# A change to a kernel

A Trainium2 kernel in Tile. Each change is traced through the code before it is run; then its result is given, and at the end why.

## The inputs

From the reference program:

~~~python
D_MODEL = 1024
BATCH = 1
SEQ = 256
DEPTH = 2
D_FF = 2816
GDN_HEADS = 8
GDN_DK = 128
GDN_DV = 128
CONV_K = 4
CHUNK = 64
MLA_HEADS = 8
Q_LORA = 384
KV_LORA = 256
QK_NOPE = 128
QK_ROPE = 64
V_HEAD = 128
ROPE_THETA = 10000.0
Q_BLOCK = 128
EPS = 1e-6
N_MOD = 9
GDN_QK = GDN_HEADS * GDN_DK
GDN_V = GDN_HEADS * GDN_DV
GDN_CONV_C = 2 * GDN_QK + GDN_V
MLA_QK = QK_NOPE + QK_ROPE
IN_SIZES = (GDN_CONV_C, GDN_V, GDN_HEADS, GDN_HEADS, Q_LORA, KV_LORA, QK_ROPE, D_MODEL, D_MODEL)
N_IN = GDN_CONV_C + GDN_V + 2 * GDN_HEADS + Q_LORA + KV_LORA + QK_ROPE + 2 * D_MODEL
GRID_W = 64
CTX_LEN = 256
N_MIXERS = 3
SSD_D_INNER = 2 * D_MODEL
SSD_HEAD_DIM = 64
SSD_N_HEADS = SSD_D_INNER // SSD_HEAD_DIM
SSD_N_GROUPS = 4
SSD_D_STATE = 128
SSD_CONV_W = 5
SSD_CHUNK = 128
SSD_GN = SSD_N_GROUPS * SSD_D_STATE
SSD_CONV_DIM = SSD_D_INNER + 2 * SSD_GN
SSD_IN_DIM = SSD_D_INNER + SSD_CONV_DIM + 2 * SSD_N_HEADS
POOL_WINDOWS = (2, 4, 8, 16)
POOL_GROUPS = 4
HY_ORDER = 2
def setup_inputs(seed=0):
    out = dict(first_inputs(seed))
    for name, value in second_inputs(seed + 1).items():
        if name != "x":
            out[name + "_2"] = value
    return out
def setup_inputs(seed=0):
    import zlib
    import numpy as np
    out = dict(_drawn_inputs(seed))
    spreads = {}
    factors = {'ada_b': 2.724,
     'mla_q_lat_gain': 8.0,
     'mla_kv_lat_gain': 4.514,
     'mla_q_norm': 8.0,
     'mla_k_norm': 8.0,
     'ctx_2': 3.927,
     'c_ctx_2': 3.368,
     'ssd_conv_b_2': 8.0,
     'ssd_d_2': 6.351,
     'ssd_norm_g_2': 13.66,
     'pool_b_2': 33.154,
     'pool_scale_2': 7.406}
    for name, (base, spread) in spreads.items():
        noise = np.random.default_rng([zlib.crc32(name.encode()), seed]).standard_normal(out[name].shape)
        drawn = base * np.exp(spread * noise) if base else spread * noise
        out[name] = __import__('jax').numpy.asarray(drawn.astype(out[name].dtype))
    for name, factor in factors.items():
        out[name] = (out[name] * factor).astype(out[name].dtype)
    return out
~~~

## The kernel

This version passes the check below. Parts that the changes do not touch are left out, as marked.

~~~python
import math
from contextlib import ExitStack
import numpy as np
import concourse.bass as bass
import concourse.tile as tile
from concourse import mybir
from concourse._compat import with_exitstack
F32 = mybir.dt.float32
R32 = mybir.dt.float32r
I32 = mybir.dt.int32
AF = mybir.ActivationFunctionType
ALU = mybir.AluOpType
AX = mybir.AxisListType
PSUM = bass.MemoryType.PSUM
P = 128
D = 1024
S = 256
NT = 2
FF = 2816
KD = D // P
EPS = 1e-6
CI = {}
def const_array():
# ... lines 24 to 31 left out
    blocks.append(("freq", np.broadcast_to((np.float32(10000.0) ** (-np.arange(half, dtype=np.float32) / half))[None], (P, half))))
    at = 0
    for n, a in blocks:
        CI[n] = (at, a.shape[1])
        at += a.shape[1]
    return np.concatenate([np.asarray(a, np.float32) for _, a in blocks], 1)
def pool_array():
    rows, cols = S // 64, 64
    def box(n, w):
        pos = np.arange(n)
        hi = np.minimum(pos + (w - w // 2), n)
        lo = np.maximum(pos - w // 2, 0)
        k = np.arange(n)[None]
        return ((k >= lo[:, None]) & (k < hi[:, None])).astype(np.float64), (hi - lo).astype(np.float64)
    out = np.zeros((4, S, S), np.float32)
    for g, w in enumerate((2, 4, 8, 16)):
        br, cr = box(rows, w)
        bc, cc = box(cols, w)
        q = np.kron(br / cr[:, None], bc / cc[:, None]) - np.eye(S)
        out[g] = q.T
    return out
CONSTS = const_array()
POOLQ = pool_array()
@with_exitstack
def block_kernel(ctx, tc, A, out, stop=None, skip=()):
    nc = tc.nc
# ... lines 58 to 66 stand in the diff
    acp = ctx.enter_context(tc.tile_pool(name="acp", bufs=1))
# ... lines 68 to 74 stand in the diff
        return f"{s}_{names[0]}"
    def ps():
        return psp.tile([P, 512], F32, tag="ps", name=nm("ps"))
    def mmb():
        return psp.tile([P, 512], F32, tag="mm", name=nm("mm"))
    def pg(dt=F32):
        return pgp.tile([P, 512], dt, tag="pg", name=nm("pg"))
    def small(n, dt=F32, tag="sm", bufs=None):
        return smp.tile([P, n], dt, tag=f"{tag}{n}", name=nm(tag), **({"bufs": bufs} if bufs else {}))
    load = nc.sync.dma_start
    con = cst.tile([P, CONSTS.shape[1]], F32, name="con")
    load(con, A["consts"])
# ... lines 87 to 90 left out
    xres = cst.tile([P, NT, D], F32, name="xres")
    def x(t, h):
        return xres[:, t, h * 512:(h + 1) * 512]
    def rows_T(dst_name, srcs):
        n = sum(a.shape[0] for a in srcs)
        st = pg()
        at = 0
        for a in srcs:
            load(st[at:at + a.shape[0], 0:P], a)
            at += a.shape[0]
# ... lines 101 to 105 left out
    def bcast_row(name, ap):
        t = cst.tile([P, ap.shape[-1]], F32, name=name)
        load(t, ap.partition_broadcast(P))
# ... lines 109 to 117 left out
    load(xres, A["x"][0].rearrange("(t p) d -> p t d", p=P))
# ... lines 119 to 123 left out
        return ap.rearrange("p (h d) -> p h d", d=P)
    def h8(ap):
        return ap.rearrange("p (h d) -> p h d", d=64)
    def bc(ap, d=P):
        return ap.unsqueeze(2).to_broadcast([P, ap.shape[1], d])
    def bcm(ap, n):
# ... lines 130 to 143 stand in the diff
        V.scalar_tensor_tensor(out=e, in0=xin, scalar=-1.0, in1=xin, op0=ALU.mult, op1=ALU.min)
        ACT.activation(e, e, AF.Exp)
        V.tensor_scalar(out=z, in0=e, scalar1=2.0, scalar2=None, op0=ALU.add)
        V.reciprocal(z, z)
        V.tensor_mul(z, z, e)
        V.tensor_mul(z2, z, z)
        V.tensor_scalar(out=q, in0=z2, scalar1=2.0 / 17, scalar2=2.0 / 15, op0=ALU.mult, op1=ALU.add)
        for d in (13, 11, 9, 7, 5, 3):
            V.tensor_mul(q, q, z2)
            V.tensor_scalar(out=q, in0=q, scalar1=2.0 / d, scalar2=None, op0=ALU.add)
        V.tensor_mul(q, q, z2)
        V.scalar_tensor_tensor(out=q, in0=q, scalar=2.0, in1=z, op0=ALU.add, op1=ALU.mult)
        V.scalar_tensor_tensor(out=o, in0=xin, scalar=0.0, in1=q, op0=ALU.max, op1=ALU.add)
    def T4(o, src):
        for sl in SL[0:src.shape[1] // P]:
            T.transpose(o[:, sl], src[:, sl], ident)
    def split(src):
        n = src.shape[1]
        hi, lo = pg(R32), pg(R32)
        ACT.copy(hi[:, 0:n], src)
        V.tensor_sub(lo[:, 0:n], src, hi[:, 0:n])
        return hi, lo
    def blocks_T(src):
        n = src.shape[1]
        q = ps()
        T4(q, src)
        hi, lo = split(q[:, 0:n])
        return [(hi[:, sl], lo[:, sl]) for sl in SL[0:n // P]]
    background = []
    pending = []
    def defer(n, fn):
        pending.append([n, fn])
    def flush():
        while pending:
            pending.pop(0)[1]()
    def tick():
        due = []
        for e in pending:
            e[0] -= 1
            if e[0] <= 0:
                due.append(e)
        for e in due:
            pending.remove(e)
            e[1]()
        if background:
            try:
                next(background[0])
            except StopIteration:
                background.pop(0)
    def need(gen):
        while gen in background:
            try:
# ... lines 196 to 215 stand in the diff
        T.matmul(o, sh, ml, start=False, stop=False)
        T.matmul(o, sl, mh, start=False, stop=last)
    class Unit:
        def __init__(self, w_ap, mm, both=False, done=None):
            self.w, self.mm, self.both, self.done = w_ap, mm, both, done
    def tok_units(src, w_ap, dst, done=None):
        cw = int(np.prod(w_ap.shape[1:]))
        kt = w_ap.shape[0] // P
        per = max(1, 1024 // cw)
        out_ = []
        for k0 in range(0, kt, per):
            n = min(per, kt - k0)
            def mm(t, ws, k0=k0):
                d = dst(t)
                for i, (wh, wl) in enumerate(ws):
                    k = k0 + i
                    sh, sl = src(k, t)
                    for c0 in range(0, cw, 512):
                        c1 = min(cw, c0 + 512)
                        mm3(d[c0 // 512][:, 0:c1 - c0], sh, sl, wh[:, c0:c1], wl[:, c0:c1], k == 0, k == kt - 1)
            out_.append(Unit(w_ap[k0 * P:(k0 + n) * P], mm, done=done if k0 + n == kt else None))
        return out_
    def feat_units(hT, w_ap, done):
        acc = []
        def mm(k0, ws):
            if not acc:
                acc.extend(mmb() for _ in range(4))
            for i, (wh, wl) in enumerate(ws):
                k = k0 + i
                for m in range(4):
                    mm3(acc[m][:, 0:S], wh[:, SL[m]], wl[:, SL[m]], hT.hi[:, k, :], hT.lo[:, k, :], k == 0, k == KD - 1)
# ... lines 247 to 270 stand in the diff
                pass
    def merge(core, fill, per):
        debt = 0.0
        for _ in core:
            debt += per
            while debt >= 1:
                debt -= 1
# ... lines 278 to 284 stand in the diff
            self.parts = parts
            self.gen = self.work()
        def sums(self, v):
            w_l = A["ada_w" if self.b == 0 else "ada_w_2"][self.l]
            self.acc = []
            for i, _ in enumerate(self.conds):
                if i == 0:
                    a = acp.tile([P, D], F32, tag="acc", name=nm("acc"))
                    self.acc.append([(a[:, h * 512:(h + 1) * 512]) for h in range(2)])
                    whole = a
                else:
                    self.acc.append([pg(), pg()])
# ... lines 297 to 310 stand in the diff
            for j in range(KD):
                T.matmul(q[:, j:j + 1], self.acc[i][j // 4][:, SL[j % 4]], ones[:, 0:1], start=True, stop=True)
            o = small(KD, tag=tag, bufs=4)
            V.tensor_add(o, q[:, 0:KD], adab[self.b, self.l][:, v * KD:(v + 1) * KD])
            return o
        def rows(self, i, v):
            o = gtp.tile([P, D], F32, tag="gate", name=nm("gate"))
            for h in range(2):
                q, br = ps(), pg()
                load(br[0:1, :], A["ada_b" if self.b == 0 else "ada_b_2"][self.l:self.l + 1, v * D + h * 512:v * D + (h + 1) * 512])
                T.matmul(q, ones, self.acc[i][h], start=True, stop=False)
                T.matmul(q, ones[0:1, :], br[0:1, :], start=False, stop=True)
                V.tensor_scalar(out=o[:, h * 512:(h + 1) * 512], in0=q, scalar1=self.mul, scalar2=self.add, op0=ALU.mult, op1=ALU.add)
            return o
        def work(self):
            v = 3 * self.s
            n = range(len(self.conds))
            if 0 in self.parts:
                yield from self.sums(v)
                self.sh = [self.cols(i, v, "msh") for i in n]
                yield
            if 1 in self.parts:
                yield from self.sums(v + 1)
                for i in n:
                    c = self.cols(i, v + 1, "msc")
                    V.scalar_tensor_tensor(out=c, in0=c, scalar=1.0, in1=gain[self.b, self.l, self.s], op0=ALU.add, op1=ALU.mult)
                    self.sc.append(c)
# ... lines 338 to 348 stand in the diff
            self.xs, self.m, self.i = xs, m, i
            self.hi = None
            self.xn = {}
        def a(self, t):
            ss, r = small(2, tag="ss"), small(1, tag="rstd")
            for h in range(2):
# ... lines 355 to 357 left out
            rsqrt(r, ss[:, 0:1], 1.0 / D, EPS, 1)
            for h in range(2):
                xn = pg()
                V.tensor_scalar(out=xn, in0=self.xs(t, h), scalar1=r, scalar2=None, op0=ALU.mult)
                self.xn[t, h] = xn
        def feat(self, t, h):
            q = ps()
            T4(q, self.xn.pop((t, h)))
            f = pg()
# ... lines 367 to 373 stand in the diff
                self.hi = hTp.tile([P, KD, S], R32, tag="hTh", name=nm("hTh"))
                self.lo = hTp.tile([P, KD, S], R32, tag="hTl", name=nm("hTl"))
            for h in range(2):
                f = h4(self.feat(t, h))
                hv = self.hi[:, h * 4:h * 4 + 4, t * P:(t + 1) * P]
                ACT.copy(hv, f)
                V.tensor_sub(self.lo[:, h * 4:h * 4 + 4, t * P:(t + 1) * P], f, hv)
        def __call__(self, k, t):
            return self.hi[:, k, t * P:(t + 1) * P], self.lo[:, k, t * P:(t + 1) * P]
    def ending(acc, xs, m, nxt, i=0):
        def done(t):
            gate = m.has("gate", i)
            for h in range(2):
                tmp = pg()
                V.tensor_mul(tmp, acc[t][h], gate[:, h * 512:(h + 1) * 512])
                V.tensor_add(xs(t, h), xs(t, h), tmp)
            nxt.a(t)
            defer(LAG, lambda: nxt.b(t))
        return done
    class Lazy(dict):
        def __init__(self, n):
            self.n = n
        def __missing__(self, t):
            self[t] = [mmb() for _ in range(self.n)]
            return self[t]
    def ffn(hT, w1, w3, w2, ending_of):
        gT = {}
        us = []
        for c0 in range(0, FF, 512):
            cw = min(512, FF - c0)
# ... lines 404 to 415 left out
        acc = Lazy(2)
# ... lines 417 to 419 left out
    def first_constants():
# ... lines 421 to 425 left out
        V.tensor_scalar(out=nega, in0=nega, scalar1=-1.0, scalar2=None, op0=ALU.mult)
# ... lines 427 to 440 left out
        c1, c2 = 6.28125, 0.0019350051879882812
# ... lines 442 to 465 left out
    def token_mix(hT, l, ending_of):
# ... lines 467 to 471 left out
        def small_units():
            us = []
            for i, (c0, cw) in enumerate(((4096, 512), (4608, 208))):
                q = Lazy(1)
                def done(t, i=i, cw=cw, q=q):
                    sm[t, i] = pg()
                    ACT.copy(sm[t, i][:, 0:cw], q[t][0][:, 0:cw])
                    if i == 1:
                        gates(t)
# ... lines 481 to 535 left out
        def qkv_units(hg, out_):
            us = []
            for part in range(3):
                def done(acc, part=part):
                    pages = [pg(), pg()]
                    for m in range(4):
                        ft = part * 8 + hg * 4 + m
                        o = pages[m // 2][:, (m % 2) * S:(m % 2 + 1) * S]
                        ACT.activation(o, acc[m], AF.Copy, scale=conv(3, ft))
                        for j in (2, 1, 0):
                            d = 3 - j
                            V.scalar_tensor_tensor(out=o[:, d:], in0=acc[m][:, 0:S - d], scalar=conv(j, ft), in1=o[:, d:],
                                                   op0=ALU.mult, op1=ALU.add)
                        if m % 2:
                            ACT.activation(pages[m // 2], pages[m // 2], AF.Silu)
                    out_[part] = pages
# ... lines 552 to 554 left out
        def gdn(hg, qkv):
# ... lines 556 to 708 left out
        def onorm(t, src, rqt, hg_=None):
# ... lines 710 to 715 left out
            ss, rs = small(4, tag="oss"), small(4, tag="ors")
            V.tensor_reduce(out=ss, in_=h4(sq), op=ALU.add, axis=AX.X)
            rsqrt(rs, ss, 1.0 / P, EPS, 4)
            V.tensor_mul(h4(o), h4(o), bc(rs))
            og.setdefault(t, []).append(o)
        zs, aT = {}, {}
        def z_units():
            us = []
            for c in range(2):
                q = Lazy(1)
                def done(t, c=c, q=q):
                    zs[t, c] = pg()
                    ACT.activation(zs[t, c], q[t][0], AF.Silu)
                    G.tensor_mul(h4(zs[t, c]), h4(zs[t, c]), bcm(gmisc["ogain"][:, l * P:(l + 1) * P], 4))
                us += tok_units(hT, w[:, 3072 + c * 512:3072 + (c + 1) * 512], q.__getitem__, done)
            return us
        def gated(c):
            for t in range(NT):
                z = zs[t, c]
                V.tensor_mul(z, z, og[t][c])
                for j, b in enumerate(blocks_T(z)):
                    aT[c * 4 + j, t] = b
                yield
        lt = lambda n: (lambda k, t: tuple(a[:, SL[k]] for a in lat[n, t]))
        bT = {}
        def up_units(i, up):
            wq = A["mla_w_q_up"][l][:, i * 768:(i + 1) * 768].rearrange("k (h c) -> k h c", c=192)
            wk = A["mla_w_kv_up"][l][:, i * 1024:(i + 1) * 1024].rearrange("k (h c) -> k h c", c=256)
            us = []
            for nme, src, ap in (("k", "k", wk[:, :, 0:P]), ("q", "q", wq[:, :, 0:P]), ("r", "q", wq[:, :, P:192]), ("v", "k", wk[:, :, P:256])):
                q = Lazy(1)
                def done(t, nme=nme, q=q):
                    up[nme, t] = q[t][0]
                    if nme == "k":
                        k_part(i, t, up)
                    elif nme == "r":
                        q_part(i, t, up)
                    elif nme == "v":
                        up["vt", t] = pg()
                        ACT.copy(up["vt", t], q[t][0])
                us += tok_units(lt(src), ap, q.__getitem__, done)
            return us
        def k_part(i, t, up):
            ss, rs, sq = small(4, tag="kss"), small(4, tag="krs"), pg()
            krr, ss2 = lat["pe", t]
            kps = up["k", t]
            ACT.activation(sq, kps, AF.Square)
            V.tensor_reduce(out=ss, in_=h4(sq), op=ALU.add, axis=AX.X)
            V.tensor_scalar(out=ss, in0=ss, scalar1=ss2, scalar2=None, op0=ALU.add)
# ... lines 765 to 768 left out
            V.tensor_mul(h8(ko[:, 0:S]), bcm(krr, 4), bc(rs, 64))
            def later():
                q = ps()
                T4(q, kn)
                up["kT", t] = pg()
                ACT.activation(up["kT", t], q, AF.Copy, scale=gm[:, 102:103])
                q = ps()
                T4(q, ko[:, 0:S])
                kr = pg()
                up["krT", t] = (kr[:, 0:S], kr[:, S:2 * S])
                G.memset(kr[64:128, 0:S], 0.0)
                G.memset(kr[0:64, S:2 * S], 0.0)
                V.tensor_copy(kr[0:64, 0:S], q[0:64, 0:S])
# ... lines 782 to 809 left out
        def attend(i, up):
            sc = 192 ** -0.5
            for t in range(NT):
                nk = t + 1
                n = nk * P
                groups = [[0, 1, 2, 3]] if nk == 1 else [[0, 1], [2, 3]]
                pr = []
                for hs in groups:
                    q = ps()
                    for s_, h in enumerate(hs):
                        for kb in range(nk):
                            o = q[:, s_ * n + kb * P:s_ * n + (kb + 1) * P]
                            T.matmul(o, up["qT", t][:, SL[h]], up["kT", kb][:, SL[h]], start=True, stop=False)
                            T.matmul(o, up["qrT", t][:, SL[h // 2]], up["krT", kb][h % 2][:, SL[h // 2]], start=False, stop=kb != t)
                            if kb == t:
                                T.matmul(o, ident, C("neg"), start=False, stop=True)
                    nh = len(hs)
                    mx, sm_ = small(nh, tag="mx"), small(nh, tag="sume")
                    p_ = pg()
                    pr.append(p_)
                    V.tensor_reduce(out=mx, in_=q[:, 0:nh * n].rearrange("p (h d) -> p h d", d=n), op=ALU.max, axis=AX.X)
                    V.tensor_scalar(out=mx, in0=mx, scalar1=-sc, scalar2=None, op0=ALU.mult)
                    for s_ in range(nh):
                        ACT.activation(p_[:, s_ * n:(s_ + 1) * n], q[:, s_ * n:(s_ + 1) * n], AF.Exp, bias=mx[:, s_:s_ + 1], scale=sc,
                                       accum_out=sm_[:, s_:s_ + 1])
                    V.reciprocal(sm_, sm_)
                    pv = p_[:, 0:nh * n].rearrange("p (h d) -> p h d", d=n)
                    V.tensor_mul(pv, pv, bc(sm_, n))
                    yield
                pT = {}
                for kb in range(nk):
                    q = ps()
                    for h in range(4):
                        gi_, s_ = (0, h) if nk == 1 else divmod(h, 2)
                        T.transpose(q[:, SL[h]], pr[gi_][:, s_ * n + kb * P:s_ * n + (kb + 1) * P], ident)
                    pT[kb] = pg()
                    V.tensor_copy(pT[kb], q)
                    yield
                q = ps()
                for sl in SL:
                    for kb in range(nk):
                        T.matmul(q[:, sl], up["vt", kb][:, sl], pT[kb][:, sl], start=kb == 0, stop=kb == nk - 1)
                hi, lo = split(q)
                for h, sl in enumerate(SL):
                    bT[i * 4 + h, t] = (hi[:, sl], lo[:, sl])
                yield
# ... lines 856 to 862 left out
        def a_units():
            us = []
            for c in range(2):
# ... lines 866 to 868 left out
                def mul(t, q, c=c):
                    V.tensor_mul(ya[t, c], ya[t, c], q)
                us += gate_units(c, 4816, keep)
                us += branch_units(c, aT, A["w_branch_a"], mul)
            return us
        def b_gate_units():
            us = []
            for c in range(2):
# ... lines 877 to 879 left out
                us += gate_units(c, 5840, keep)
            return us
        def b_units():
            us = []
            for c in range(2):
                def mul(t, q, c=c):
                    V.tensor_mul(gb_[t, c], gb_[t, c], q)
                    V.tensor_add(gb_[t, c], gb_[t, c], ya[t, c])
                    def later():
                        for j, b in enumerate(blocks_T(gb_[t, c])):
                            yT[c * 4 + j, t] = b
                    defer(2, later)
                us += branch_units(c, bT, A["w_branch_b"], mul)
            return us
        run(stream(small_units()))
        qkv0, qkv1 = {}, {}
        la = latents()
# ... lines 897 to 923 stand in the diff
    HS = 32
    sc_ = {}
    def second_constants():
        sc_["conv"] = rows_T("sconv", [A["ssd_conv_w_2"][0].rearrange("j (k p) -> (j k) p", p=P)])
        sc_["misc"] = rows_T("smisc", [r128(A["ssd_conv_b_2"][0]), r128(A["ssd_norm_g_2"][0])])
        sc_["dtb"] = bcast_row("sdtb", A["ssd_dt_bias_2"][0].rearrange("d h -> (d h)"))
        sc_["dsk"] = bcast_row("sdsk", A["ssd_d_2"][0])
        n = bcast_row("snega", A["ssd_a_log_2"][0].rearrange("d h -> (d h)"))
# ... lines 932 to 938 stand in the diff
            for m in range(4):
                ft = ft0 + m
                cw = lambda j: sc_["conv"][:, j * 24 + ft:j * 24 + ft + 1]
                o = pages[m // 2][:, (m % 2) * S:(m % 2 + 1) * S]
                ACT.activation(o, acc[m], AF.Identity, scale=cw(2), bias=sc_["misc"][:, ft:ft + 1])
                for j in (0, 1):
                    d = 2 - j
                    V.scalar_tensor_tensor(out=o[:, d:], in0=acc[m][:, 0:S - d], scalar=cw(j), in1=o[:, d:], op0=ALU.mult, op1=ALU.add)
                for j in (3, 4):
                    d = j - 2
                    V.scalar_tensor_tensor(out=o[:, 0:S - d], in0=acc[m][:, d:], scalar=cw(j), in1=o[:, 0:S - d], op0=ALU.mult, op1=ALU.add)
                if m % 2:
                    ACT.activation(pages[m // 2], pages[m // 2], AF.Silu)
            out_.extend(pages)
        return feat_units(hT, sw[:, c0:c0 + 512], done)
    def to_tok(pages, t):
        q = ps()
        for h in range(4):
            T.transpose(q[:, SL[h]], at2(pages, h, t), ident)
        return q
    class Dt:
        def __init__(self, hT):
            self.dt, self.dA, self.ex, self.dx = {}, {}, {}, {}
            q = Lazy(1)
            self.units = tok_units(hT, sw[:, 5120:5184], q.__getitem__, lambda t: self.make(t, q[t][0]))
        def make(self, t, q):
            xa = small(64, tag="sxa", bufs=1)
# ... lines 966 to 989 left out
    def ssd_ctx(hT):
# ... lines 991 to 994 left out
        xT = [[] for _ in range(4)]
        us = [stream(conv_units(hT, 2048 + g * 512, g * 4, xT[g])) for g in range(4)]
        def core(g):
            if g == 0:
                for t in range(NT):
                    Bt[t] = pg()
                    V.tensor_copy(Bt[t], to_tok(BT, t))
                    yield
            xt = {}
            for t in range(NT):
                xt[t] = pg()
                ACT.copy(xt[t], to_tok(xT[g], t))
                yield
            for d in range(2):
                st = {}
                for t in range(NT):
                    e = dt.ended(xt[t], d, t, g)
                    st[t] = ps()
                    T.matmul(st[t], Bt[t][:, SL[g]], e, start=True, stop=True)
                    yield
                f, s_ = (0, 1) if d == 0 else (1, 0)
                h0 = pg()
                ACT.copy(h0, st[f])
                load(sc_["hctx"][d * 4 + g], dt.decayed(h0, d, s_, g, st[s_]))
                yield
        run(us[0])
# ... lines 1021 to 1027 stand in the diff
        BT, CT, Bt, cbm = [], [], {}, {}
        xT = [[] for _ in range(4)]
        z = {}
        def z_units(g):
            q = Lazy(1)
            def done(t):
                z[g, t] = pg()
                ACT.activation(z[g, t], q[t][0], AF.Silu)
            return tok_units(hT, sw[:, g * 512:(g + 1) * 512], q.__getitem__, done)
        fills = [stream(conv_units(hT, 2048 + g * 512, g * 4, xT[g]) + z_units(g)) for g in range(4)]
        run(stream(dt.units))
        run(stream(conv_units(hT, 4096, 16, BT) + conv_units(hT, 4608, 20, CT)))
        def shared():
            for t in range(NT):
                Bt[t] = pg()
                ACT.copy(Bt[t], to_tok(BT, t))
                q = ps()
                for g in range(4):
                    T.matmul(q[:, SL[g]], at2(BT, g, t), at2(CT, g, t), start=True, stop=True)
                for d in range(2):
                    cbm[d, t] = pg()
                    V.tensor_mul(h4(cbm[d, t]), h4(q), bcm(C("le" if d == 0 else "ge"), 4))
                yield
        y = {}
        def core(g):
# ... lines 1053 to 1076 left out
            for t in range(NT):
                yq = ps()
                for i in range(2):
                    W = {}
                    for d in range(2):
# ... lines 1082 to 1088 left out
                        for j in range(4):
                            V.scalar_tensor_tensor(out=W[d][:, SL[j]], in0=W[d][:, SL[j]], scalar=dt.dt[t][:, h0 + j:h0 + j + 1],
                                                   in1=cbm[d, t][:, SL[g]], op0=ALU.mult, op1=ALU.mult)
                        yield
                    for j in range(4):
                        hs = slice((i * 4 + j) * 64, (i * 4 + j + 1) * 64)
                        for d in range(2):
                            T.matmul(yq[:, hs], W[d][:, SL[j]], xt[t][:, hs], start=d == 0, stop=d == 1)
# ... lines 1097 to 1100 left out
                sq, ss, rs = pg(), small(1, tag="yss"), small(1, tag="yrs")
                ACT.activation(sq, yy, AF.Square, accum_out=ss)
                rsqrt(rs, ss, 1.0 / 512, EPS, 1)
                V.tensor_scalar(out=yy, in0=yy, scalar1=rs, scalar2=None, op0=ALU.mult)
                yield
        gT = {}
        def outs():
            for g in range(4):
                for t in range(NT):
                    q = ps()
                    T4(q, y[g, t])
                    hi, lo = pg(R32), pg(R32)
                    for j, sl in enumerate(SL):
                        ng = sc_["misc"][:, 24 + g * 4 + j:24 + g * 4 + j + 1]
                        ACT.activation(hi[:, sl], q[:, sl], AF.Copy, scale=ng)
# ... lines 1116 to 1129 stand in the diff
        acc = Lazy(2)
        merge(stream(tok_units(lambda k, t: gT[k, t], A["ssd_w_out_2"][0], acc.__getitem__, ending_of(acc))), o, 0.5)
        run(o)
    class PoolPrep(Prep):
        def b(self, t):
            for h in range(2):
                f = self.feat(t, h)
# ... lines 1137 to 1139 left out
                ACT.copy(u, q)
                self.xn["u", t, h] = u
    def pool_mix(prep, m, nxt):
        u = prep.xn
        acc = Lazy(2)
        rows = {}
        for h in range(2):
            pb, psc = pg(), pg()
            load(pb, A["pool_b_2"][0].rearrange("g d -> (g d)")[h * 512:(h + 1) * 512].partition_broadcast(P))
            load(psc, A["pool_scale_2"][0, h * 512:(h + 1) * 512].partition_broadcast(P))
            V.tensor_mul(psc, psc, m.has("gate", 0)[:, h * 512:(h + 1) * 512])
            rows[h] = (pb, psc)
        us = []
# ... lines 1153 to 1174 left out
    class Final:
        def a(self, t):
# ... lines 1177 to 1181 left out
            rsqrt(r, ss[:, 0:1], 1.0 / D, EPS, 1)
            for h in range(2):
                o, fg = pg(), pg()
                load(fg, A["final_g_2"][h * 512:(h + 1) * 512].partition_broadcast(P))
                V.scalar_tensor_tensor(out=o, in0=x(t, h), scalar=r, in1=fg, op0=ALU.mult, op1=ALU.mult)
                load(out[0, t * P:(t + 1) * P, h * 512:(h + 1) * 512], o)
        def b(self, t):
            pass
    class Stop(Final):
        def a(self, t):
            load(out[0, t * P:(t + 1) * P, :], xres[:, t, :])
# ... lines 1193 to 1197 left out
    if "second" not in skip:
        subs += [(1, 0, 0, 0.5, 0.0), (1, 0, 1, 1.0, 0.0), (1, 0, 2, 0.5, 0.0), (1, 1, 0, 0.5, 0.0)]
    if "third" not in skip:
        subs += [(1, 1, 1, 1.0, 0.0), (1, 1, 2, 0.5, 0.0)]
    subs = [s_ for s_ in subs if s_[0:3] not in skip]
    if stop is not None:
        subs = subs[0:[s_[0:3] for s_ in subs].index(stop) + 1]
# ... lines 1205 to 1211 stand in the diff
        for t in range(NT):
            for h in range(2):
                load(xc(t, h), A["ctx_2"][0, t * P:(t + 1) * P, h * 512:(h + 1) * 512])
        p0, p1 = Prep(xc, m0, 1), Prep(xc, m1, 1)
        for t in range(NT):
            p0.a(t)
            p0.b(t)
# ... lines 1219 to 1224 stand in the diff
        ssd_ctx(p1)
        flush()
    def prep_of(i):
        if i == len(subs):
            return Final() if stop is None else Stop()
        key = subs[i][0:3]
        return (PoolPrep if key == (1, 1, 1) else Prep)(x, mods[key])
# ... lines 1232 to 1237 left out
    for i, s_ in enumerate(subs):
        key = s_[0:3]
        m = mods[key]
        nxt = prep_of(i + 1)
        background.append(m.gen)
        if key == (1, 0, 1):
            g2 = Mods(1, 0, 1, 1.0, 0.0, parts=(2,))
            background.append(g2.gen)
            m = g2
        if i + 1 < len(subs):
            background.append(mods[subs[i + 1][0:3]].gen)
# ... lines 1249 to 1251 left out
        elif key == (1, 1, 1):
            pool_mix(cur, m, nxt)
        elif key[0] == 0 and key[2] == 1:
            token_mix(cur, key[1], end)
        elif key[0] == 0:
            n = "ffn1" if key[2] == 0 else "ffn2"
# ... lines 1258 to 1263 stand in the diff
def build(nc, shapes, stop=None, skip=()):
    A = {}
    for n, (shape, dt) in shapes.items():
        A[n] = nc.dram_tensor(n, shape, mybir.dt.from_np(np.dtype(dt)), kind="ExternalInput").ap()
    out = nc.dram_tensor("out_0_dram", (1, S, D), F32, kind="ExternalOutput").ap()
    with tile.TileContext(nc) as tc:
# ... lines 1270 to 1275 left out
def kernel(**inputs):
# ... lines 1277 to 1280 left out
    build(nc, {n: (a.shape, a.dtype) for n, a in arrays.items()})
    r = _run(nc, [arrays], core_ids=[0])
    return r.results[0]["out_0_dram"]
~~~

## The check

Each version is built for the chip and then run in the instruction-level simulator with its race detector on. The run must end, and the outputs must be finite and agree with the reference within bounds. A version can fail by a data race, a semaphore race, a deadlock, NaN or inf, wrong values, a read of memory that it has not written, or a refusal by the build. The simulator fills memory that was never written with NaN and refuses most reads of bytes that still belong to an earlier tile. Tile gives a tile its slot at its first write; tiles of one tag take their slots in the order in which the code first writes them, while other ready work may be reordered; a deadlock over slots is found when the kernel is built.

## Change 1, to the kernel above

~~~diff
--- before.py
+++ after.py
@@ -58,9 +58,9 @@
     V, G, T = nc.vector, nc.gpsimd, nc.tensor
     ACT = nc.scalar
     cst = ctx.enter_context(tc.tile_pool(name="cst", bufs=1))
-    rawp = ctx.enter_context(tc.tile_pool(name="rawp", bufs=6))
-    hip = ctx.enter_context(tc.tile_pool(name="hip", bufs=6))
-    lop = ctx.enter_context(tc.tile_pool(name="lop", bufs=6))
+    rawp = ctx.enter_context(tc.tile_pool(name="rawp", bufs=4))
+    hip = ctx.enter_context(tc.tile_pool(name="hip", bufs=7))
+    lop = ctx.enter_context(tc.tile_pool(name="lop", bufs=7))
     hTp = ctx.enter_context(tc.tile_pool(name="hTp", bufs=1))
     pgp = ctx.enter_context(tc.tile_pool(name="pgp", bufs=33))
     adp = ctx.enter_context(tc.tile_pool(name="adp", bufs=2))
@@ -68,7 +68,7 @@
     gtp = ctx.enter_context(tc.tile_pool(name="gtp", bufs=2))
     smp = ctx.enter_context(tc.tile_pool(name="smp", bufs=2))
     psp = ctx.enter_context(tc.tile_pool(name="psp", bufs=4, space=PSUM))
-    LAG = 3
+    LAG = 4
     names = [0]
     def nm(s):
         names[0] += 1
@@ -130,14 +130,17 @@
         return ap.unsqueeze(1).to_broadcast([P, n, ap.shape[1]])
     SL = [slice(h * P, (h + 1) * P) for h in range(4)]
     def rsqrt(out_, in_, scale, eps, n):
-        xe, y, t = small(n, tag="rx"), small(n, tag="ry"), small(n, tag="rt")
+        v, y, t = small(n, tag="rx"), small(n, tag="ry"), small(n, tag="rt")
         i = small(n, I32, tag="ri")
-        V.tensor_scalar(out=xe, in0=in_, scalar1=scale, scalar2=eps, op0=ALU.mult, op1=ALU.add)
-        V.tensor_scalar(out=i, in0=xe.bitcast(I32), scalar1=1, scalar2=None, op0=ALU.logical_shift_right)
-        V.tensor_scalar(out=y.bitcast(I32), in0=i, scalar1=-1, scalar2=0x5F3759DF, op0=ALU.mult, op1=ALU.add)
+        V.tensor_scalar(out=v, in0=in_, scalar1=-0.5 * scale, scalar2=-0.5 * eps, op0=ALU.mult, op1=ALU.add)
+        V.tensor_scalar(out=i, in0=v.bitcast(I32), scalar1=1, scalar2=None, op0=ALU.logical_shift_right)
+        V.tensor_scalar(out=y.bitcast(I32), in0=i, scalar1=-1, scalar2=0x5F3759DF - 0x400000 + 0x40000000, op0=ALU.mult, op1=ALU.add)
         for k in range(3):
-            V.tensor_mul(t, y, y)
-            V.scalar_tensor_tensor(out=t, in0=xe, scalar=-0.5, in1=t, op0=ALU.mult, op1=ALU.mult)
+            if n == 1:
+                V.scalar_tensor_tensor(out=t, in0=y, scalar=v, in1=y, op0=ALU.mult, op1=ALU.mult)
+            else:
+                V.tensor_mul(t, y, y)
+                V.tensor_mul(t, t, v)
             V.scalar_tensor_tensor(out=(out_ if k == 2 else y), in0=t, scalar=1.5, in1=y, op0=ALU.add, op1=ALU.mult)
     def softplus(o, xin, n):
         e, z, z2, q = (small(n, tag=f"sp{i}", bufs=1) for i in range(4))
@@ -196,20 +199,27 @@
                 next(background[0])
             except StopIteration:
                 background.pop(0)
+    last = {}
+    NOSYNC = mybir.DependencyInfo(mybir.DependencyClass.NoSync, mybir.DependencyReason.DATA)
+    def in_order(kind, ins):
+        ins = ins.ins
+        if kind in last:
+            tc.add_manual_dep(ins, last[kind].name, NOSYNC, reason="weights in order")
+        last[kind] = ins
     def load_unit(w_ap):
         n = w_ap.shape[0] // P
         cw = int(np.prod(w_ap.shape[1:]))
         raw = rawp.tile([P, 1024], F32, tag="raw", name=nm("raw"))
         if len(w_ap.shape) == 2:
-            load(raw[:, 0:n * cw].rearrange("p (k c) -> p k c", c=cw), w_ap.rearrange("(k p) c -> p k c", p=P))
+            in_order("dma", load(raw[:, 0:n * cw].rearrange("p (k c) -> p k c", c=cw), w_ap.rearrange("(k p) c -> p k c", p=P)))
         else:
             for i in range(n):
-                load(raw[:, i * cw:(i + 1) * cw].rearrange("p (h c) -> p h c", c=w_ap.shape[2]), w_ap[i * P:(i + 1) * P])
+                in_order("dma", load(raw[:, i * cw:(i + 1) * cw].rearrange("p (h c) -> p h c", c=w_ap.shape[2]), w_ap[i * P:(i + 1) * P]))
         hi = hip.tile([P, 1024], R32, tag="hi", name=nm("hi"))
         lo = lop.tile([P, 1024], R32, tag="lo", name=nm("lo"))
         m = n * cw
-        ACT.copy(hi[:, 0:m], raw[:, 0:m])
-        V.tensor_sub(lo[:, 0:m], raw[:, 0:m], hi[:, 0:m])
+        in_order("hi", ACT.copy(hi[:, 0:m], raw[:, 0:m]))
+        in_order("lo", V.tensor_sub(lo[:, 0:m], raw[:, 0:m], hi[:, 0:m]))
         return [(hi[:, i * cw:(i + 1) * cw], lo[:, i * cw:(i + 1) * cw]) for i in range(n)]
     def mm3(o, sh, sl, mh, ml, first, last):
         T.matmul(o, sh, mh, start=first, stop=False)
@@ -247,24 +257,33 @@
         us = [Unit(w_ap[k0 * P:(k0 + 2) * P], lambda t, ws, k0=k0: mm(k0, ws), both=True) for k0 in range(0, KD, 2)]
         us[-1].done = lambda t: done([a[:, 0:S] for a in acc])
         return us
+    pipe = []
+    def second():
+        u, ws = pipe.pop(0)
+        u.mm(1, ws)
+        if u.done:
+            u.done(1)
     def stream(units):
-        units = list(units)
-        ws = {}
-        for i in range(len(units) + LAG):
-            if i < len(units):
-                u = units[i]
-                ws[i] = load_unit(u.w)
-                if not u.both:
-                    u.mm(0, ws[i])
-                    if u.done:
-                        u.done(0)
-            if i >= LAG:
-                u = units[i - LAG]
-                u.mm(1, ws.pop(i - LAG))
+        for u in units:
+            ws = load_unit(u.w)
+            if not u.both:
+                u.mm(0, ws)
                 if u.done:
-                    u.done(1)
+                    u.done(0)
+            pipe.append((u, ws))
+            if len(pipe) > LAG:
+                second()
             tick()
             yield
+    def drain():
+        while pipe:
+            second()
+            tick()
+    def advance(gen, n=None):
+        for _ in range(LAG if n is None else n):
+            if next(gen, StopIteration) is StopIteration:
+                drain()
+                return
     def run(*gens):
         for g_ in gens:
             for _ in g_:
@@ -278,7 +297,8 @@
                 if next(fill, StopIteration) is StopIteration:
                     debt = -1e9
     class Mods:
-        def __init__(self, b, l, s, mul, add, conds=None, parts=(0, 1, 2)):
+        def __init__(self, b, l, s, mul, add, conds=None, parts=(0, 1, 2), quick=False):
+            self.quick = quick
             self.b, self.l, self.s, self.mul, self.add = b, l, s, mul, add
             self.conds = conds or [8 * b]
             self.sh, self.sc, self.gate = [], [], []
@@ -297,14 +317,22 @@
             for k in range(KD):
                 a = adp.tile([P, D], F32, tag="ad", name=nm("ad"))
                 load(a, w_l[k * P:(k + 1) * P, v * D:(v + 1) * D])
-                for i, c0 in enumerate(self.conds):
+                for i, c0 in reversed(list(enumerate(self.conds))):
                     sc = cond[:, c0 + k:c0 + k + 1]
                     todo = [(whole, a)] if i == 0 else [(self.acc[i][h], a[:, h * 512:(h + 1) * 512]) for h in range(2)]
                     for o, w in todo:
                         if k == 0:
-                            V.tensor_scalar(out=o, in0=w, scalar1=sc, scalar2=None, op0=ALU.mult)
+                            ACT.activation(o, w, AF.Copy, scale=sc)
+                        elif self.quick and (k % 2 or i == 0):
+                            V.scalar_tensor_tensor(out=o, in0=w, scalar=sc, in1=o, op0=ALU.mult, op1=ALU.add)
                         else:
-                            V.scalar_tensor_tensor(out=o, in0=w, scalar=sc, in1=o, op0=ALU.mult, op1=ALU.add)
+                            if i == 0:
+                                ACT.activation(w, w, AF.Copy, scale=sc)
+                                G.tensor_add(o, o, w)
+                            else:
+                                p_ = pg()
+                                ACT.activation(p_, w, AF.Copy, scale=sc)
+                                G.tensor_add(o, o, p_)
                 yield
         def cols(self, i, v, tag):
             q = ps()
@@ -338,11 +366,20 @@
                 yield
             if 2 in self.parts:
                 yield from self.sums(v + 2)
-                self.gate = [self.rows(i, v + 2) for i in n]
+                for i in n:
+                    o = self.rows(i, v + 2)
+                    if i == 0 and len(self.conds) > 1:
+                        load(sc_["grow"], o[0:1, :])
+                        o = None
+                    self.gate.append(o)
                 yield
         def has(self, attr, i):
             while len(getattr(self, attr)) <= i:
                 next(self.gen)
+            if getattr(self, attr)[i] is None:
+                o = gtp.tile([P, D], F32, tag="gate", name=nm("gate"))
+                load(o, sc_["grow"][0, :].partition_broadcast(P))
+                getattr(self, attr)[i] = o
             return getattr(self, attr)[i]
     class Prep:
         def __init__(self, xs, m, i=0):
@@ -367,7 +404,10 @@
             sh, sc = self.m.has("sh", self.i), self.m.has("sc", self.i)
             for j in range(4):
                 k = h * 4 + j
-                V.tensor_scalar(out=f[:, SL[j]], in0=q[:, SL[j]], scalar1=sc[:, k:k + 1], scalar2=sh[:, k:k + 1], op0=ALU.mult, op1=ALU.add)
+                if j % 2:
+                    ACT.activation(f[:, SL[j]], q[:, SL[j]], AF.Identity, scale=sc[:, k:k + 1], bias=sh[:, k:k + 1])
+                else:
+                    V.tensor_scalar(out=f[:, SL[j]], in0=q[:, SL[j]], scalar1=sc[:, k:k + 1], scalar2=sh[:, k:k + 1], op0=ALU.mult, op1=ALU.add)
             return f
         def b(self, t):
             if self.hi is None:
@@ -897,27 +937,26 @@
         merge(stream(qkv_units(0, qkv0)), la, 0.5)
         run(la)
         c1 = stream(qkv_units(1, qkv1))
-        merge(gdn(0, qkv0), c1, 0.3)
+        advance(c1)
+        merge(gdn(0, qkv0), c1, 0.2)
         run(c1)
         zg = stream(z_units())
-        merge(gdn(1, qkv1), zg, 0.3)
+        advance(zg)
+        merge(gdn(1, qkv1), zg, 0.1)
         run(zg)
         up0, up1 = {}, {}
         s0 = stream(up_units(0, up0))
-        ga = gated(0)
-        merge(s0, ga, 0.25)
-        run(ga, gated(1))
-        flush()
+        advance(s0)
+        run(gated(0), s0, gated(1))
         fa = stream(a_units())
-        merge(attend(0, up0), fa, 1)
-        s1 = stream(up_units(1, up1))
-        run(s1)
-        flush()
-        merge(attend(1, up1), fa, 1)
+        advance(fa, LAG + 2)
+        merge(attend(0, up0), fa, 0.5)
+        run(stream(up_units(1, up1)))
+        advance(fa, LAG + 2)
+        merge(attend(1, up1), fa, 0.5)
         run(fa)
         run(stream(b_gate_units()))
         run(stream(b_units()))
-        flush()
         acc = Lazy(2)
         run(stream(tok_units(lambda k, t: yT[k, t], A["w_out"][l], acc.__getitem__, ending_of(acc))))
     sw = A["ssd_w_in_2"][0]
@@ -932,7 +971,9 @@
         ACT.activation(n, n, AF.Exp)
         V.tensor_scalar(out=n, in0=n, scalar1=-1.0, scalar2=None, op0=ALU.mult)
         sc_["nega"] = n
-        sc_["hctx"] = ctx.enter_context(tc.tile_pool(name="hcd", bufs=1, space=bass.MemoryType.DRAM)).tile([8, P, 512], F32, name="hctx")
+        dram = ctx.enter_context(tc.tile_pool(name="dram", bufs=1, space=bass.MemoryType.DRAM))
+        sc_["hctx"] = dram.tile([8, P, 512], F32, name="hctx")
+        sc_["grow"] = dram.tile([1, D], F32, name="grow")
     def conv_units(hT, c0, ft0, out_):
         def done(acc):
             pages = [pg(), pg()]
@@ -1021,7 +1062,10 @@
         for g in range(4):
             c = core(g)
             if g < 3:
+                advance(us[g + 1])
                 merge(us[g + 1], c, 1.3)
+            else:
+                drain()
             run(c)
     def ssd_lat(hT, ending_of):
         dt = Dt(hT)
@@ -1116,14 +1160,15 @@
                         V.scalar_tensor_tensor(out=lo[:, sl], in0=q[:, sl], scalar=ng, in1=hi[:, sl], op0=ALU.mult, op1=ALU.subtract)
                         gT[g * 4 + j, t] = (hi[:, sl], lo[:, sl])
                     yield
-        sh = shared()
-        merge(fills[0], sh, 0.2)
-        run(sh)
+        advance(fills[0])
+        run(shared(), fills[0])
         for g in range(4):
             if g < 3:
-                merge(core(g), fills[g + 1], 0.6)
+                advance(fills[g + 1])
+                merge(core(g), fills[g + 1], 0.3)
                 run(fills[g + 1])
             else:
+                drain()
                 run(core(g))
         o = outs()
         next(o), next(o)
@@ -1205,7 +1250,7 @@
     mods = {s_[0:3]: Mods(*s_) for s_ in subs}
     if "second" not in skip:
         second_constants()
-        mods[1, 0, 0] = m0 = Mods(1, 0, 0, 0.5, 0.0, [8, 16])
+        mods[1, 0, 0] = m0 = Mods(1, 0, 0, 0.5, 0.0, [8, 16], quick=True)
         mods[1, 0, 1] = m1 = Mods(1, 0, 1, 1.0, 0.0, [8, 16], parts=(0, 1))
         xcp = [pg() for _ in range(4)]
         xc = lambda t, h: xcp[t * 2 + h]
@@ -1219,6 +1264,7 @@
         background.append(m0.gen)
         background.append(m1.gen)
         run(ffn(p0, *wffn(0, 0), lambda acc: ending(acc, xc, m0, p1, 1)))
+        drain()
         flush()
         if "first" not in skip:
             background.append(mods[0, 0, 0].gen)
@@ -1258,6 +1304,7 @@
             run(ffn(cur, A[f"{n}_w1"][key[1]], A[f"{n}_w3"][key[1]], A[f"{n}_w2"][key[1]], end))
         else:
             run(ffn(cur, *wffn(key[1], key[2] // 2), end))
+        drain()
         flush()
         cur = nxt
 _SKIP = ("hy_",)
~~~

### Trace

**Step 1, the hunks in order.**
- Pools: raw 6 to 4, hi and lo 6 to 7 slots of 4 KiB a partition. `LAG` goes from 3 to 4.
- `rsqrt`: `v` holds -0.5 times the argument, with a new magic constant and a pointer scalar when n is 1.
- `load_unit`: NoSync edges chain the weight DMAs, the copies and the subtractions.
- `stream`: one shared `pipe` replaces the per-stream dictionary. `drain` and `advance` are new. Tags mm, hi and lo are touched.
- `Mods`: sums move to ACT and GpSimd, and one gate goes through DRAM tile `grow`.
- `Prep.feat`: odd blocks go to ACT.
- Token mix, `ssd_ctx`, `ssd_lat`: `advance` before merges, some `flush` removed, `drain` added.
- `second_constants`: a DRAM pool with `hctx` and `grow`.
- Top level: `quick=True`, and `drain()` before `flush()`.

**Step 2, space.** The sum 4+7+7 equals 6+6+6, so SBUF is unchanged. PSUM holds tag ps with 4 and tag mm with 4, each `[P, 512]` F32, which is one 2 KiB bank. All 8 banks are taken, and mm has exactly 4 slots.

**Step 3, rsqrt.** Is the constant right with a negative `v`? The bits of v are 0x80000000 + b - 0x800000, where b is the bits of the positive argument. A logical shift gives 0x40000000 + (b>>1) - 0x400000. Subtracting this from `0x5F3759DF - 0x400000 + 0x40000000` leaves 0x5F3759DF - (b>>1), the old seed. The sum runs in fp32, the constant is near 2.67e9 and the result near 1.1e9, so it fits int32. The rounding is of a few hundred units, which three Newton steps absorb. `t` is v·y·y in both branches, and (t+1.5)·y is the Newton step. This closes.

**Step 4, Mods.** The reversed loop lets condition 1 read `a` before condition 0 overwrites it by `ACT.activation(w, w, ...)`. All operands of `G.tensor_add` are SBUF tiles (acc, ad, pg), so GpSimd meets no PSUM. `grow` is written by `load(sc_["grow"], o[0:1, :])` before `has` can see the None that triggers the read, and `second_constants()` creates it before those generators run. No fault here.

**Step 5, weight slots with the shared pipe.** After `pipe.append`, `if len(pipe) > LAG: second()` holds the pipe at 4 between steps and 5 inside one. Seven hi slots cover the 5 tiles the code holds at once, leaving room for 2 further units to be prefetched. Taken alone this is enough. The mm tiles must be looked at together with it.

**Step 6, mm tiles at a feature-to-token boundary.** `feat_units` makes 4 units per group (`range(0, KD, 2)` with KD 8), all `both=True`. Their matmuls run only in `second()`, and the first call does `acc.extend(mmb() for _ in range(4))`, then writes all four tiles. `tok_units` with cw 512 has per = 2 and kt = 8, so also 4 units, and each runs `u.mm(0, ws)` directly after its load.

Old order, LAG 3: a last feature group at indices n-4..n-1 ran its first `mm` at index n-1. The four accumulators were therefore written before the token unit at index n wrote its tile.

New order, LAG 4: when index n arrives the pipe holds all four units of the last feature group, none of them multiplied. The step at n runs `load_unit`, then `u.mm(0, ws)`, which first-writes the token tile A, then `second()`, which first-writes acc0 to acc3. So the mm order is A, acc0, acc1, acc2, acc3: five tiles for four slots.

**Step 7, does A free itself in time?** Take the printed place: `run(c1)`, `zg = stream(z_units())`, `advance(zg)`. Stream c1 has 12 units (3 parts of 4), and at its end the pipe holds u8..u11, the whole of part 2. No printed line drains it here.

- z0: A takes one mm slot. u8 then writes acc0, acc1, acc2 into the other three, and acc3 must wait for A's release.
- A is released after `done(0)`, whose ACT read needs the group complete, so it needs `mm(0)` of z1, z2 and z3 (`k == kt - 1` is in z3).
- Could z1..z3 be issued ahead of acc3? Other ready work may be reordered, so z1 and z2 can be. Their hi tiles are the sixth and seventh: u8, u9, u10, u11, z0, z1, z2.
- z3 needs an eighth hi tile, and likewise an eighth lo tile. It must wait for a release among those seven.
- u8 to u11 each feed `acc[m]` for m = 0..3, so none is released before its acc3 matmuls.
- z0, z1 and z2 are each read again by `u.mm(1, ws)` for t = 1. That mm tile is first written after acc3 in code order, so it cannot go first.

The cycle is: acc3 waits for A, A waits for z3's `mm(0)`, z3 waits for a hi slot, and the slot waits for acc3. Nothing breaks it.

**Step 8, can another release interfere?** The part-1 accumulators are freed by u7's `done`, which supplies the four slots used above and no fifth. The ps tag has its own banks. `in_order` only fixes the order of weight work more tightly. Interleaving from `gdn(0, qkv0)` is over by then; its lines are left out, but the two tags' order above comes from `stream` alone.

**Step 9, a second place.** In `ssd_lat`, `conv_units(...) + z_units(g)` is one stream: 4 feature units, then 4 token units of cw 512. At the first z unit the four conv units are all unmultiplied in the pipe, giving the same five mm tiles and eight weight tiles. So the fault needs no stream boundary. The `ffn` unit list is left out and is not counted.

**Step 10, remaining places.** In `feat`, ACT with scale and bias as `[P, 1]` pointers reading PSUM is legal. `advance(s0)` pushes out the four z units before `gated(0)` reads `zs`. After `run(b_gate_units)` the next stream pushes out the rest likewise. Top-level `drain()` precedes `flush()`, so deferred preparations exist before they are flushed. Some `latents` lines are left out; no finding rests on them.

**Step 11, weighing.** Only the slot cycle stands. It follows from tile order and counts, on every schedule that keeps first writes in code order, and it is met when the kernel is built, before any value is computed. The forecast is a deadlock over the mm and hi/lo slots.

Verdict before the run: it deadlocks (chance of passing: 8 in 100).

### Result

The version deadlocked.

~~~text
DeadlockException: Deadlock detected!
Tile hi_1490_7087 (needed by I-7089, InstTensorCopy from kernel.py::221) is waiting for a slot of tag 'hi' of pool 'hip' (bufs=7); all of that tag's slots are held by hi_1360_6513, hi_1380_6590, hi_1400_6672, hi_1415_6741, hi_1476_6974, hi_1484_7015, hi_1487_7051.
Tile mm_1482_6988 (needed by I-6998, InstMatmult from kernel.py::225) is waiting for a slot of tag 'mm' of pool 'psp' (bufs=4); all of that tag's slots are held by mm_1478_6978, mm_1479_6985, mm_1480_6986, mm_1481_6987.
Tile ad_2167_9821 (needed by I-9822, InstDMACopy from kernel.py::319) is waiting for a slot of tag 'ad' of pool 'adp' (bufs=2); all of that tag's slots are held by ad_2153_9764, ad_2158_9788.
Tile acc_2152_9763 (needed by I-9766, InstActivation from kernel.py::325) is waiting for a slot of tag 'acc' of pool 'acp' (bufs=1); all of that tag's slots are held by acc_2105_9552.
Tile raw_1613_7549 (needed by I-7550, InstDMACopy from kernel.py::214) is waiting for a slot of tag 'raw' of pool 'rawp' (bufs=4); all of that tag's slots are held by raw_1489_7085, raw_1529_7257, raw_1560_7359, raw_1586_7453.
If the tiles on a line above must be live at the same time, raise bufs= for their tag or give some of them another tag.
  line 1328, in kernel: build(nc, {n: (a.shape, a.dtype) for n, a in arrays.items()})
  line 1316, in build: with tile.TileContext(nc) as tc:
~~~

## Trying a fix

Steps 6 and 7 found it. mm_1478 is A, mm_1479 to mm_1481 are acc0 to acc2, and mm_1482 is acc3. The seven hi holders, hi_1360 to hi_1487, are u8 to u11 and z0 to z2; hi_1490 is z3. The accumulators must be written before A.

~~~diff
--- before.py
+++ after.py
@@ -267,4 +267,6 @@
         for u in units:
             ws = load_unit(u.w)
+            if len(pipe) == LAG:
+                second()
             if not u.both:
                 u.mm(0, ws)
@@ -272,6 +274,4 @@
                     u.done(0)
             pipe.append((u, ws))
-            if len(pipe) > LAG:
-                second()
             tick()
             yield
~~~

With `second()` ahead of `u.mm(0, ws)`, acc0 to acc3 take all four mm slots before A. A waits for u11, whose multiplication needs neither A nor z3. At most five hi tiles are held in code order, below seven. Each step still runs one `second()`, so `advance` and `ssd_lat` keep their counts. Callbacks for t = 1 now precede new t = 0 callbacks; left-out `ffn` and pool lines, and values never yet simulated, remain the risk. Chance of passing: 80 in 100.

The patched version passed the check.

The run confirms the swap in `stream`: the patched version passes the check, and it was not run on a chip. It cures the fault with `LAG` at 4. The first token matmul at the boundary now waits until a feature accumulator is freed. "Each step still runs one `second()`" is false until the pipe holds four units. "Must be written before A" is too strong: by the trace's counts an eighth hi and lo slot would break its cycle too, though no run tried that.

## Why change 1 failed

The case turns on the rule that a tag's tiles are first written in code order, which Tile keeps while other ready work may move.

Before the change, LAG 3 had the fourth feature unit's own step run the first `mm`, so the accumulators were written before any token tile. A stream run to its end, as c1 is, also emptied itself through `range(len(units) + LAG)`, so none of its units crossed unmultiplied into the next stream.

On a chip. The build stops while the instructions are being ordered, so no program exists and nothing reaches a chip.

The trace in hindsight. The trace's forecast of a deadlock was right, by the right cause. Steps 6 and 7 decided it, with the fifth mm tile and the eighth hi tile, and both hold against the message. Step 7's choice of place stays likely, since the message does not name the stream. Step 9's second place, the single stream of conv and z units in `ssd_lat`, was not shown to fail by any run; the patched version covers it with the same lines in `stream`. The left-out lines of `ffn`, `latents` and `gdn` carried no finding.

To carry over. When a change delays part of a pipeline's work across streams or raises its lag, list the first writes of each shared tag at every boundary between kinds of work, and count them against its slots. Then check whether the release of an earlier tile needs a slot, of any tag, that the delayed work still holds.
